# A change to a kernel

A Trainium2 kernel in raw Bass. Each change is traced through the code before it is run; then its result is given, and at the end why.

## The inputs

From the reference program:

~~~python
D_MODEL = 1024
BATCH = 1
SEQ = 256
DEPTH = 1
D_RNN = 1024
RNN_BLOCKS = 16
RNN_BLOCK = D_RNN // RNN_BLOCKS
CONV_W = 4
RGLRU_C = 8.0
N_HEADS = 8
HEAD_DIM = 64
V_DIM = 2 * HEAD_DIM
ATT_QK = N_HEADS * 2 * HEAD_DIM
ATT_V = N_HEADS * V_DIM
Q_BLOCK = 128
N_BRANCH = 2
D_IN = 2 * D_RNN + 2 * ATT_QK + ATT_V + N_BRANCH * D_MODEL
NUM_BUCKETS = 32
MAX_EXACT = NUM_BUCKETS // 2
MAX_DISTANCE = 128
N_EXPERTS = 32
TOP_K = 4
D_FF = D_MODEL
SWIGLU_LIMIT = 7.0
SWIGLU_ALPHA = 1.702
MOE_BLOCK = 128
EPS = 1e-6
NEG_INF = -1e30
kernel_name = 'hybrid_rglru_diffattn_moe_block'
_drawn_inputs = setup_inputs
def setup_inputs(seed: int = 0) -> dict:
    key = jax.random.key(seed)
    ks = jax.random.split(key, 32)
    L = DEPTH
    def nrm(k, shape, scale):
        return jax.random.normal(k, shape, jnp.float32) * scale
    a0 = jax.random.uniform(ks[9], (L, D_RNN), jnp.float32, 0.9, 0.999)
    return {
        'x': nrm(ks[0], (BATCH, SEQ, D_MODEL), 1.0),
        'norm_mix_g': 1.0 + nrm(ks[1], (L, D_MODEL), 0.05),
        'w_in': nrm(ks[2], (L, D_MODEL, D_IN), D_MODEL ** -0.5),
        'conv_w': nrm(ks[3], (L, CONV_W, D_RNN), CONV_W ** -0.5),
        'conv_b': nrm(ks[4], (L, D_RNN), 0.02),
        'w_rg_a': nrm(ks[5], (L, RNN_BLOCKS, RNN_BLOCK, RNN_BLOCK), RNN_BLOCK ** -0.5),
        'b_rg_a': nrm(ks[6], (L, RNN_BLOCKS, RNN_BLOCK), 0.02),
        'w_rg_x': nrm(ks[7], (L, RNN_BLOCKS, RNN_BLOCK, RNN_BLOCK), RNN_BLOCK ** -0.5),
        'b_rg_x': nrm(ks[8], (L, RNN_BLOCKS, RNN_BLOCK), 0.02),
        'lru_lambda': jnp.log(a0) - jnp.log1p(-a0),
        'diff_lambda_q1': nrm(ks[10], (L, HEAD_DIM), 0.1),
        'diff_lambda_k1': nrm(ks[11], (L, HEAD_DIM), 0.1),
        'diff_lambda_q2': nrm(ks[12], (L, HEAD_DIM), 0.1),
        'diff_lambda_k2': nrm(ks[13], (L, HEAD_DIM), 0.1),
        'subln_g': 1.0 + nrm(ks[14], (L, V_DIM), 0.05),
        'rel_bias_table': nrm(ks[15], (NUM_BUCKETS, N_HEADS), 0.3),
        'w_proj_rnn': nrm(ks[16], (L, D_RNN, D_MODEL), D_RNN ** -0.5),
        'w_proj_att': nrm(ks[17], (L, ATT_V, D_MODEL), ATT_V ** -0.5),
        'w_out': nrm(ks[18], (L, D_MODEL, D_MODEL), D_MODEL ** -0.5),
        'norm_ffn_g': 1.0 + nrm(ks[19], (L, D_MODEL), 0.05),
        'w_router': nrm(ks[20], (L, D_MODEL, N_EXPERTS), D_MODEL ** -0.5),
        'b_router': nrm(ks[21], (L, N_EXPERTS), 0.01),
        'w_gate_e': nrm(ks[22], (L, N_EXPERTS, D_MODEL, D_FF), D_MODEL ** -0.5),
        'b_gate_e': nrm(ks[23], (L, N_EXPERTS, D_FF), 0.02),
        'w_up_e': nrm(ks[24], (L, N_EXPERTS, D_MODEL, D_FF), D_MODEL ** -0.5),
        'b_up_e': nrm(ks[25], (L, N_EXPERTS, D_FF), 0.02),
        'w_down_e': nrm(ks[26], (L, N_EXPERTS, D_FF, D_MODEL), D_FF ** -0.5),
        'b_down_e': nrm(ks[27], (L, N_EXPERTS, D_MODEL), 0.02),
        'norm_final_g': 1.0 + nrm(ks[28], (D_MODEL,), 0.05),
    }
def setup_inputs(seed=0):
    import zlib
    import numpy as np
    out = dict(_drawn_inputs(seed))
    spreads = {}
    factors = {'b_rg_a': 20.541,
     'b_rg_x': 14.037,
     'diff_lambda_q1': 4.374,
     'b_gate_e': 6.717,
     'b_up_e': 8.0,
     'b_down_e': 6.354,
     'b_router': 2.73}
    for name, (base, spread) in spreads.items():
        noise = np.random.default_rng([zlib.crc32(name.encode()), seed]).standard_normal(out[name].shape)
        drawn = base * np.exp(spread * noise) if base else spread * noise
        out[name] = __import__('jax').numpy.asarray(drawn.astype(out[name].dtype))
    for name, factor in factors.items():
        out[name] = (out[name] * factor).astype(out[name].dtype)
    return out
~~~

## The kernel

This version passes the check below. Parts that the changes do not touch are left out, as marked.

~~~python
import math
from contextlib import ExitStack
import numpy as np
import concourse.bass as bass
from concourse import mybir
F32 = mybir.dt.float32
BF16 = mybir.dt.bfloat16
I32 = mybir.dt.int32
ALU = mybir.AluOpType
ACT = mybir.ActivationFunctionType
AX_X = mybir.AxisListType.X
P = 128
D = 1024
KC = D // P
T = 256
TT = T // P
H = 8
HD = 64
VD = 128
RB = 64
NBUCKET = 32
NE = 32
TOPK = 4
JB = 64
JOBS = 52
MORE = JOBS - NE
BODY = 5
RING = 5
CH = 512
NQ = 2
KQ = KC // NQ
DIFFS = 384
EPS = 1e-6
NEG = -1e30
LIMIT = 7.0
SWIGLU_ALPHA = 1.702
RGLRU_C = 8.0
LAM_INIT = 0.8 - 0.6 * math.exp(-0.3 * 0)
GELU_A = 0.044715
GELU_B = math.sqrt(2.0 / math.pi)
V_CONVW, V_CONVB, V_BA, V_BX, V_LAM, V_SUB, V_FFN = 0, 32, 40, 48, 56, 64, 65
NV = 73
MIX = ["xr", "v", "q", "k", "gr", "g0", "g1"]
COLUMN = {"xr": 0, "gr": D, "q": 2 * D, "k": 3 * D, "v": 4 * D, "g0": 5 * D, "g1": 6 * D}
STREAM = [(m, c) for m in MIX + ["prnn", "patt", "out"] for c in range(D // CH)]
UNITS = ([(m, c, b) for m, c in STREAM if m != "out" for b in range(2)]
         + [("out", c, t) for c in range(D // CH) for t in range(TT)])
def unit(name, n=0):
    return [i for i, (m, _, _) in enumerate(UNITS) if m == name][n]
def units_through(i):
    return max(u for u, (m, c, _) in enumerate(UNITS) if (m, c) == STREAM[i]) + 1
def bucket_onehot():
    out = np.zeros((NBUCKET + 1, DIFFS), np.float32)
    half = NBUCKET // 2
    for m in range(DIFFS):
        n = T - 1 - m
        if n < 0:
            b = NBUCKET
        elif n < half:
            b = n
        else:
            b = min(half + int(math.log(n / half) / math.log(128 / half) * half), NBUCKET - 1)
        out[b, m] = 1.0
    return out
SIGNALS = """gain_loaded gain_turned gain_ready x_loaded_0 x_loaded_1 vectors_loaded
block_diagonals_cleared block_diagonals_loaded onehot_loaded
rel_loaded lambda_vectors_loaded bias_vector_stored bias_tile_loaded router_loaded ffn_norm_loaded
final_norm_loaded
bias_rows_loaded down_biases_loaded x_again_loaded out_stored
identity_ready constants_ready bias_rows_cleared bias_row_terms triangle_ready job_tiles_cleared
x_squared x_ms x_std x_normed vectors_turned vectors_ready norm_turned norm_low_ready norm_high_ready
bias_vector_done bias_vector_ready lambda_sums_ready lambda_exps_ready softplus_in
softplus_exp softplus_ready conv_ready gates_done gates_out decay_ready multiplier_in
multiplier_ready scan_ready gelu_square gelu_in gelu_tanh rnn_ready
scores_done scores_ready exps_done weights_ready weights_turned weights_out head_done head_out
heads_squared heads_summed heads_ms heads_std att_ready merged mixed
unit_done unit_out projection_out router_scaled
# ... lines 78 to 81 left out
JOB_SIGNALS = """selection gathered_low gathered_high input_low input_high expert_onehot gate_done gate_clamped
sigmoid gate_ready up_done up_clamped activation activation_turned activation_out weighted_selection
scatter_turned scatter_ready half_used down_done output_half_out output_out scattered""".split()
def hybrid_block(nc, A, out):
    with ExitStack() as ctx:
        def sb(name, shape, dt=F32):
            return ctx.enter_context(nc.sbuf_tensor(name, shape, dt))
        def sem(name):
            return ctx.enter_context(nc.semaphore(name))
        WG = sb("w_gate_sb", [P, KC, D])
        WU = sb("w_up_sb", [P, KC, D])
        WD = sb("w_down_sb", [P, KC, D])
        wst = WD[:, :, :].rearrange("p a n -> p (a n)").rearrange("p (s k n) -> p s k n", s=2, k=KC)
        arena = sb("arena", [P, 12, 2048])
        def tile(n, a=KC, off=0, size=2048):
            return arena[:, n, off:off + size].rearrange("p (a b) -> p a b", a=a)
        hT = tile(0)
        hn = tile(1, TT)
        oT = tile(1)
        xrT = tile(2)
        xcT = tile(3)
        rT = tile(4)
        iT = tile(5)
        yrT = tile(6)
        onehot = arena[0:NBUCKET + 1, 6, 0:DIFFS]
        bias_vec = arena[0:H, 6, DIFFS:2 * DIFFS]
        blkd = tile(7, 16)
        qT = tile(7)
        osq = tile(7)
        orr = tile(8)
# ... lines 112 to 128 left out
        def rt(off, *shape):
            ap = arena[:, 11, off:off + math.prod(shape)]
            return ap.rearrange("p (a b) -> p a b", a=shape[0]) if len(shape) == 2 else ap
# ... lines 132 to 140 left out
        ident = sb("ident", [P, P])
# ... lines 142 to 146 left out
        gainT = sb("gainT", [P, KC])
        pv = sb("pv", [NV, P])
# ... lines 149 to 153 left out
        rel = sb("rel", [NBUCKET + 1, H])
        lamv = sb("lamv", [P, 4, HD])
        lam = sb("lam", [P, 8])
        small = sb("small", [P, TT, 8])
# ... lines 158 to 160 left out
        st = sb("st", [P, 2, 12])
# ... lines 162 to 174 left out
        edge = [ctx.enter_context(nc.psum_tensor(f"bank{i}", [P, 512], F32)) for i in (0, 1)]
        both = [ctx.enter_context(nc.psum_tensor(f"banks{i}", [P, 2, 512], F32)) for i in (2, 4)]
        last = [ctx.enter_context(nc.psum_tensor(f"bank{i}", [P, 512], F32)) for i in (6, 7)]
        bank = edge + [two[:, n, :] for two in both for n in range(2)] + last
        def halves(ps):
            return ps[:, :].rearrange("p (a b) -> p a b", a=2)
        def quarters(ps):
            return ps[:, :].rearrange("p (a b) -> p a b", a=4)
        slot_place = [bank[7][:, 0:NE], bank[0][:, 2 * NE:3 * NE]]
        scratch = nc.dram_tensor("bias_scratch", (H, DIFFS), F32, kind="Internal").ap()
        s = {n: sem(n) for n in SIGNALS}
        job = {n: sem(f"job_{n}") for n in JOB_SIGNALS}
        chunk_loaded = [sem("chunk_loaded_0"), sem("chunk_loaded_1")]
        half_loaded = [[sem(f"ring_{n}_loaded_{q}") for q in range(NQ)] for n in range(RING)]
        dve_order = sem("dve_order")
        def pair_slot(i, x):
            return (6 * i + x) % RING
        def pair_turn(it, i, x):
            return it * (6 * BODY // RING * 16) + 16 * ((6 * i + x) // RING + 1)
        def broadcast(a, shape):
            return bass.AP(a.tensor, a.offset, [[0, P], [1, shape]])
        block = ctx.enter_context(nc.Block())
        @block.sync
        def _(eng):
            for t in range(TT):
                eng.dma_start(hn[:, t, :], A["x"][0, t * P:(t + 1) * P, :]).then_inc(s[f"x_loaded_{t}"], 16)
            eng.dma_start(gain[:, :], A["norm_mix_g"].rearrange("l (c p) -> (l c) p", p=P)).then_inc(s["gain_loaded"], 16)
            def chunk(i):
                m, c = STREAM[i]
                if m in COLUMN:
                    w, col = A["w_in"][0], COLUMN[m] + c * CH
                else:
                    w, col = A[{"prnn": "w_proj_rnn", "patt": "w_proj_att", "out": "w_out"}[m]][0], c * CH
                if i >= 2:
                    eng.wait_ge(s["unit_done"], units_through(i - 2))
                eng.dma_start(wst[:, i % 2], w[:, col:col + CH].rearrange("(k p) n -> p k n", p=P)
                              ).then_inc(chunk_loaded[i % 2], 16)
            chunk(0)
            for r, a in ((V_CONVB, A["conv_b"]), (V_LAM, A["lru_lambda"])):
                eng.dma_start(pv[r:r + KC, :], a.rearrange("l (c p) -> (l c) p", p=P)).then_inc(s["vectors_loaded"], 16)
            eng.dma_start(pv[V_CONVW:V_CONVW + 4 * KC, :], A["conv_w"].rearrange("l w (c p) -> (l w c) p", p=P)
                          ).then_inc(s["vectors_loaded"], 16)
            for r, a in ((V_BA, A["b_rg_a"]), (V_BX, A["b_rg_x"])):
                eng.dma_start(pv[r:r + KC, :], a.rearrange("l (c b) d -> (l c) (b d)", b=2)
                              ).then_inc(s["vectors_loaded"], 16)
            eng.dma_start(pv[V_SUB:V_SUB + 1, :], A["subln_g"]).then_inc(s["vectors_loaded"], 16)
            eng.dma_start(pv[V_FFN:V_FFN + KC, :], A["norm_ffn_g"].rearrange("l (c p) -> (l c) p", p=P)
                          ).then_inc(s["vectors_loaded"], 16)
            eng.dma_start(rel[0:NBUCKET, :], A["rel_bias_table"]).then_inc(s["rel_loaded"], 16)
            eng.dma_start(onehot, A["bucket_onehot"]).then_inc(s["onehot_loaded"], 16)
            chunk(1)
            for n, name in enumerate(["diff_lambda_q1", "diff_lambda_k1", "diff_lambda_q2", "diff_lambda_k2"]):
                eng.dma_start(lamv[:, n, :], broadcast(A[name], HD)).then_inc(s["lambda_vectors_loaded"], 16)
            eng.wait_ge(s["block_diagonals_cleared"], 1)
            for g, name in enumerate(["w_rg_a", "w_rg_x"]):
                for half in range(2):
                    src = A[name][0].rearrange("(n b) c d -> b c n d", b=2)[half]
                    eng.dma_start(blkd[half * RB:(half + 1) * RB, g * KC:(g + 1) * KC, half * RB:(half + 1) * RB],
                                  src).then_inc(s["block_diagonals_loaded"], 16)
            eng.dma_start(wr[:, :, :], A["w_router"][0].rearrange("(k p) e -> p k e", p=P)
                          ).then_inc(s["router_loaded"], 16)
# ... lines 236 to 245 left out
            def expert_load(m, slot, q, expert):
                rows = D // NQ
                src = A[m][0][expert, q * rows:(q + 1) * rows, :].rearrange("a (p k) n -> p (a k) n", p=P)
                eng.dma_start(ring[slot][:, q * KQ:(q + 1) * KQ, :], src).then_inc(half_loaded[slot][q], 16)
            for i in range(4, len(STREAM)):
                chunk(i)
# ... lines 252 to 278 left out
            for q in range(NQ):
                eng.wait_ge(s["unit_done"], unit("out", 2 * q + 1) + 1)
                expert_load("w_down_e", 4, q, slice(0, 1))
            def expert_of(n):
                e = eng.value_load(jobi[0:1, n:n + 1] if isinstance(n, int) else jobi[0:1, bass.ds(n, 1)], min_val=0, max_val=NE - 1)
                return bass.ds(e, 1)
            def second_down(it, i, expert):
                for q in range(NQ):
                    eng.wait_ge(job["half_used"], it * (10 * BODY) + (10 * i + q + 1))
                    expert_load("w_down_e", pair_slot(i, 5), q, expert)
            def next_pair(it, i, first, second):
                for x, m, expert in ((6, "w_gate_e", first), (7, "w_up_e", first), (8, "w_gate_e", second),
                                     (9, "w_up_e", second), (10, "w_down_e", first)):
                    for q in range(NQ):
                        if x < 9:
                            eng.wait_ge(job["half_used"], it * (10 * BODY) + (10 * i + 2 * (x - 5) + q + 1))
                        elif q == 0:
                            eng.wait_ge(job["half_used"], it * (10 * BODY) + (10 * i + x))
                        else:
                            eng.wait_ge(job["down_done"], it * (2 * BODY) + (2 * i + x - 8))
                        expert_load(m, pair_slot(i, x), q, expert)
# ... lines 300 to 312 left out
            for t in range(TT):
                for half, ready in enumerate((s["fin_low"], s["fin_high"])):
                    eng.wait_ge(ready, t + 1)
                    eng.dma_start(out[0, t * P:(t + 1) * P, half * CH:(half + 1) * CH],
                                  result[:, t, half * CH:(half + 1) * CH]).then_inc(s["out_stored"], 16)
            eng.wait_ge(s["out_stored"], 16 * 2 * TT)
        @block.gpsimd
        def _(eng):
            eng.memset(ident[:, :], 0.0).then_inc(s["identity_ready"], 1)
            eng.wait_ge(s["identity_ready"], 1)
            eng.affine_select(out=ident[:, :], in_=ident[:, :], compare_op=ALU.not_equal, fill=1.0, base=0,
                              pattern=[[-1, P]], channel_multiplier=1).then_inc(s["identity_ready"], 1)
            eng.wait_ge(s["identity_ready"], 2)
            eng.memset(rel[NBUCKET:NBUCKET + 1, :], NEG).then_inc(s["constants_ready"], 1)
            eng.wait_ge(s["constants_ready"], 1)
            eng.memset(blkd[:, :, :], 0.0).then_inc(s["block_diagonals_cleared"], 1)
            eng.wait_ge(s["block_diagonals_cleared"], 1)
            eng.memset(ones[:, :], 1.0).then_inc(s["constants_ready"], 1)
            eng.wait_ge(s["constants_ready"], 2)
            eng.iota(iota_slot[:, :].rearrange("p (a b) -> p a b", a=2), [[0, 2], [1, JB]], base=1,
                     channel_multiplier=0, allow_small_or_imprecise_dtypes=True).then_inc(s["constants_ready"], 1)
            eng.wait_ge(s["constants_ready"], 3)
            eng.iota(iota_job[:, :], [[1, JOBS]], base=0, channel_multiplier=0,
                     allow_small_or_imprecise_dtypes=True).then_inc(s["constants_ready"], 1)
            eng.wait_ge(s["constants_ready"], 4)
            eng.iota(ecol[:, :], [[1, 1]], base=0, channel_multiplier=1,
                     allow_small_or_imprecise_dtypes=True).then_inc(s["constants_ready"], 1)
            eng.wait_ge(s["constants_ready"], 5)
            eng.memset(brow, 0.0).then_inc(s["bias_rows_cleared"], 1)
            eng.wait_ge(s["bias_rows_cleared"], 1)
            eng.wait_ge(s["decay_ready"], 2 * KC)
            eng.memset(ohj, 0.0).then_inc(s["job_tiles_cleared"], 1)
            eng.wait_ge(s["job_tiles_cleared"], 1)
            eng.wait_ge(s["weights_ready"], H)
            eng.wait_ge(s["bias_rows_loaded"], 16 * 6)
            eng.tensor_copy(bpart, brow).then_inc(s["bias_row_terms"], 1)
            eng.wait_ge(s["bias_row_terms"], 1)
            eng.tensor_tensor(brest[NE:2 * NE], brow[NE:2 * NE], bpart[NE:2 * NE], ALU.subtract)
            eng.tensor_tensor(brest[2 * NE:3 * NE], brow[2 * NE:3 * NE], bpart[2 * NE:3 * NE], ALU.subtract
                              ).then_inc(s["bias_row_terms"], 1)
            eng.wait_ge(s["bias_row_terms"], 2)
            eng.tensor_copy(bpart[NE:2 * NE], brest[NE:2 * NE])
            eng.tensor_copy(bpart[2 * NE:3 * NE], brest[2 * NE:3 * NE]).then_inc(s["bias_row_terms"], 1)
            eng.wait_ge(s["bias_row_terms"], 3)
            eng.tensor_tensor(brest[2 * NE:3 * NE], brest[2 * NE:3 * NE], bpart[2 * NE:3 * NE], ALU.subtract
                              ).then_inc(s["bias_row_terms"], 1)
            eng.wait_ge(s["bias_row_terms"], 4)
            eng.tensor_copy(bpart[2 * NE:3 * NE], brest[2 * NE:3 * NE]).then_inc(s["bias_row_terms"], 1)
            eng.wait_ge(s["bias_row_terms"], 5)
            eng.wait_ge(s["weights_turned"], H)
            eng.memset(tri, 1.0).then_inc(s["triangle_ready"], 1)
            eng.wait_ge(s["triangle_ready"], 1)
            eng.affine_select(out=tri, in_=tri, compare_op=ALU.is_ge, fill=0.0, base=0,
                              pattern=[[1, P]], channel_multiplier=-1).then_inc(s["triangle_ready"], 1)
        @block.scalar
        def _(eng):
            for t in range(TT):
                eng.wait_ge(s[f"x_loaded_{t}"], 16)
                eng.activation(tile(2 + t)[:, 0:4, :].rearrange("p a b -> p (a b)"), hn[:, t, :], ACT.Square,
                               scale=D ** -0.5, accum_out=small[:, t, 0:1]).then_inc(s["x_squared"], 1)
                eng.wait_ge(s["x_ms"], t + 1)
                eng.activation(small[:, t, 3:4], small[:, t, 2:3], ACT.Sqrt).then_inc(s["x_std"], 1)
            eng.wait_ge(s["gain_ready"], 1)
            for t in range(TT):
                eng.wait_ge(s["norm_turned"], 2 * t + 1)
                for c in range(KC // 2):
                    eng.activation(hT[:, c, t * P:(t + 1) * P], bank[2 + 2 * t][:, c * P:(c + 1) * P],
                                   ACT.Copy, scale=gainT[:, c:c + 1]
                                   ).then_inc(s["norm_low_ready"], 1)
            eng.wait_ge(s["softplus_in"], 1)
            eng.activation(sp[:, 1, :], sp[:, 0, :], ACT.Exp, scale=-1.0).then_inc(s["softplus_exp"], 1)
            eng.wait_ge(s["lambda_sums_ready"], 2)
            eng.activation(lam[:, 2:4], lam[:, 0:2], ACT.Exp).then_inc(s["lambda_exps_ready"], 1)
            def unit_out(u):
                m, c, b = UNITS[u]
                ps = bank[u % 2]
                f = 4 * c + 2 * b
                eng.wait_ge(s["unit_done"], u + 1)
                if m == "v":
                    ins = eng.activation(vS[:, b, c * CH:(c + 1) * CH], ps[:, :], ACT.Copy)
# ... lines 393 to 428 left out
            eng.wait_ge(s["multiplier_in"], 1)
            eng.activation(rT[:, :, :], rT[:, :, :], ACT.Sqrt).then_inc(s["multiplier_ready"], 1)
            def exps(h):
                b = h % 2
                eng.wait_ge(s["scores_ready"], h + 1)
                for n, (o, w) in enumerate(((0, 256), (256, 256), (512, 128), (640, 128))):
                    eng.activation(sc[:, b, o:o + w], sc[:, b, o:o + w], ACT.Exp, bias=st[:, b, n:n + 1],
                                   accum_out=st[:, b, 4 + n:5 + n]).then_inc(s["exps_done"], 1)
            def weights_out(h):
                if h >= 1:
                    eng.wait_ge(s["head_done"], h)
                eng.wait_ge(s["weights_turned"], h + 1)
                eng.activation(wT[:, :], bank[6][:, 0:384], ACT.Copy).then_inc(s["weights_out"], 1)
            def head_out(h):
                eng.wait_ge(s["head_done"], h + 1)
                eng.activation(oT[:, h, ::-1], bank[7][:, 0:T], ACT.Copy
                               ).then_inc(s["head_out"], 1)
            for step in range(12):
# ... lines 447 to 456 left out
                if step == 7:
                    eng.wait_ge(s["gelu_in"], 1)
                    eng.activation(xcT[:, :, :], xcT[:, :, :], ACT.Tanh, scale=GELU_B).then_inc(s["gelu_tanh"], 1)
            eng.wait_ge(s["head_out"], H)
            eng.activation(osq[:, :, :], oT[:, :, :], ACT.Square).then_inc(s["heads_squared"], 1)
            eng.wait_ge(s["heads_ms"], 4)
            eng.activation(orr[:, :, :], orr[:, :, :], ACT.Sqrt).then_inc(s["heads_std"], 1)
            def square(part, t, c, n, squared, junk):
                if n > 0:
                    eng.wait_ge(squared, n)
                eng.activation(junk, part, ACT.Square, scale=D ** -0.5,
                               accum_out=small[:, t, c:c + 1]).then_inc(squared, 1)
            def root(t, name):
                eng.wait_ge(s[f"{name}_ms"], t + 1)
                eng.activation(small[:, t, 3:4], small[:, t, 2:3], ACT.Sqrt).then_inc(s[f"{name}_std"], 1)
            def exps_of_logits(t):
                eng.wait_ge(s["top_ready"], t + 1)
                eng.activation(r_exp[:, t, :], r_log[:, t, :], ACT.Exp, bias=r_nmx[:, t:t + 1]
                               ).then_inc(s["route_exps"], 1)
# ... lines 476 to 495 left out
            def one_pair(it, i):
                def sigmoid(b):
                    n = it * (2 * BODY) + (2 * i + b + 1)
                    eng.wait_ge(job["gate_clamped"], n)
                    eng.wait_ge(job["gate_ready"], n)
                    eng.activation(sg, gm, ACT.Sigmoid, scale=SWIGLU_ALPHA).then_inc(job["sigmoid"], 1)
                def activation_out(b):
                    eng.wait_ge(job["activation_turned"], it * (2 * BODY) + (2 * i + b + 2))
                    eng.activation(avT[b], quarters(bank[0 if b else 3]), ACT.Copy).then_inc(job["activation_out"], 1)
                def output_out(b):
                    ps = bank[1 if b else 3]
                    eng.wait_ge(job["down_done"], it * (2 * BODY) + (2 * i + b + 1))
                    eng.activation(ys[1 - b][JB:P], ps[JB:P, :], ACT.Copy).then_inc(job["output_half_out"], 1)
                    eng.activation(ys[b][0:JB], ps[0:JB, :], ACT.Copy).then_inc(job["output_out"], 1)
# ... lines 510 to 532 left out
        @block.vector
        def _(eng):
            count = [0]
            def link(ins):
                count[0] += 1
                ins.then_inc(dve_order, 1)
                eng.wait_ge(dve_order, count[0])
            for t in range(TT):
                eng.wait_ge(s["x_squared"], t + 1)
                eng.tensor_scalar(small[:, t, 2:3], small[:, t, 0:1], EPS, None, ALU.add).then_inc(s["x_ms"], 1)
                eng.wait_ge(s["x_std"], t + 1)
                link(eng.reciprocal(small[:, t, 4:5], small[:, t, 3:4]))
                eng.tensor_scalar(hn[:, t, :], hn[:, t, :], small[:, t, 4:5], None, ALU.mult
                                  ).then_inc(s["x_normed"], 1)
                if t == 0:
                    eng.wait_ge(s["gain_turned"], 1)
                    eng.tensor_copy(gainT[:, :], bank[7][:, 0:KC]).then_inc(s["gain_ready"], 1)
            eng.wait_ge(s["gain_ready"], 1)
            for t in range(TT):
                eng.wait_ge(s["norm_turned"], 2 * t + 2)
                for c in range(KC // 2, KC):
                    eng.tensor_scalar(hT[:, c, t * P:(t + 1) * P], bank[3 + 2 * t][:, (c - 4) * P:(c - 3) * P],
                                      gainT[:, c:c + 1], None, ALU.mult
                                      ).then_inc(s["norm_high_ready"], 1)
            eng.wait_ge(s["vectors_turned"], 1)
            eng.tensor_copy(pvT[:, :], bank[7][:, 0:NV]).then_inc(s["vectors_ready"], 1)
            eng.wait_ge(s["bias_vector_done"], 1)
            eng.tensor_copy(bias_vec, bank[6][0:H, 0:DIFFS]).then_inc(s["bias_vector_ready"], 1)
            eng.wait_ge(s["vectors_ready"], 1)
            lruT = pvT[:, V_LAM:V_LAM + KC]
            eng.scalar_tensor_tensor(out=sp[:, 0, :], in0=lruT, scalar=-1.0, in1=lruT, op0=ALU.mult,
                                     op1=ALU.max).then_inc(s["softplus_in"], 1)
            link(eng.tensor_scalar(sp[:, 6, :], lruT, -1.0, 0.0, ALU.mult, ALU.max))
            eng.wait_ge(s["softplus_exp"], 1)
            link(eng.tensor_scalar(sp[:, 2, :], sp[:, 1, :], 2.0, None, ALU.add))
            link(eng.reciprocal(sp[:, 3, :], sp[:, 2, :]))
# ... lines 569 to 591 left out
                    def tap(w):
                        return pvT[:, V_CONVW + w * KC + c:V_CONVW + w * KC + c + 1]
# ... lines 594 to 659 left out
            def gated(u):
                m, c, b = UNITS[u]
                f = 4 * c + 2 * b
                g = iT if m == "prnn" else rT
                eng.wait_ge(s["unit_done"], u + 1)
                ins = eng.scalar_tensor_tensor(out=g[:, f:f + 2, :], in0=g[:, f:f + 2, :], scalar=1.0,
                                               in1=halves(bank[u % 2]), op0=ALU.add, op1=ALU.mult)
                ins.then_inc(s["projection_out"], 1)
                if m == "patt":
                    eng.wait_ge(s["projection_out"], u + 1 - unit("prnn"))
                    eng.tensor_tensor(iT[:, f:f + 2, :], iT[:, f:f + 2, :], rT[:, f:f + 2, :], ALU.add
                                      ).then_inc(s["merged"], 1)
# ... lines 672 to 696 left out
            def expert_onehot(n):
                eng.tensor_scalar(ohb, ones[:, 0:JB], ohj[:, n], None, ALU.mult).then_inc(job["expert_onehot"], 1)
            eng.wait_ge(s["merged"], 4)
            expert_onehot(slice(0, 1))
            def mean_square(t, name, count):
                eng.wait_ge(s[f"{name}_squared"], count)
                eng.tensor_scalar(small[:, t, 2:3], small[:, t, 0:1], small[:, t, 1:2], EPS, ALU.add, ALU.add
                                  ).then_inc(s[f"{name}_ms"], 1)
            def mix(n):
                c, t = divmod(n, TT)
                eng.wait_ge(s["unit_done"], unit("out", n) + 1)
                part = x2[:, t, c * CH:(c + 1) * CH]
                eng.scalar_tensor_tensor(out=part, in0=bank[n % 2][:, :], scalar=0.5, in1=part, op0=ALU.mult,
                                         op1=ALU.add).then_inc(s["mixed"], 1)
            def turned_out(t):
                eng.wait_ge(s["ffn_turned"], t + 3)
                eng.tensor_copy(xT[:, 4:8, t * P:(t + 1) * P], quarters(bank[2 + t])).then_inc(s["ffn_high_out"], 1)
            def top(t):
                eng.wait_ge(s["mixed_std"], t + 1)
                link(eng.reciprocal(small[:, t, 4:5], small[:, t, 3:4]))
                eng.wait_ge(s["logits_done"], t + 1)
                link(eng.scalar_tensor_tensor(out=r_log[:, t, :], in0=bank[0][:, t * NE:(t + 1) * NE],
                                              scalar=small[:, t, 4:5], in1=brb[:, :], op0=ALU.mult, op1=ALU.add))
                link(eng.max(r_max[:, t, :], r_log[:, t, :]))
# ... lines 721 to 733 left out
            def slots_in(t):
                eng.wait_ge(s["slots_done"], t + 1)
                eng.wait_ge(s["mask_ready"], t + 1)
                eng.tensor_tensor(jcol[:, t, 0:NE], slot_place[t], r_mask[:, t, :], ALU.mult
                                  ).then_inc(s["slot_columns_ready"], 1)
            def select(t, jobs):
                for b in range(2):
                    ins = eng.tensor_scalar(sel[:, t, b * JB:(b + 1) * JB], iota_slot[:, 0:JB], jcol[:, t, jobs[b]],
                                            small[:, t, 4:5], ALU.is_equal, ALU.mult)
                return ins
            def input_in(q, ps, done):
                scale = g2T[:, q, :].rearrange("p (c a) -> p c a", a=1).to_broadcast([P, KQ, P])
                eng.tensor_tensor(xgT[:, q * KQ:(q + 1) * KQ, :], quarters(ps), scale, ALU.mult).then_inc(done, 1)
# ... lines 747 to 811 left out
            turns = eng.value_load(jobi[0:1, JOBS:JOBS + 1], min_val=3, max_val=5)
            def one_pair(it, i, another=True):
                n = it * (2 * BODY) + 2 * i
                def column(m):
                    return bass.ds(n + m, 1)
                def gate_in(b):
                    eng.wait_ge(job["gate_done"], n + (b + 1))
                    eng.tensor_scalar(gm, bank[0][:, :], LIMIT, None, ALU.min).then_inc(job["gate_clamped"], 1)
                    eng.wait_ge(job["gate_clamped"], n + (b + 1))
                    eng.wait_ge(job["sigmoid"], n + (b + 1))
                    eng.tensor_tensor(gm, gm, sg, ALU.mult).then_inc(job["gate_ready"], 1)
                def up_in(b):
                    eng.wait_ge(job["up_done"], n + (b + 1))
                    eng.tensor_scalar(uc, bank[1][:, :], LIMIT, -LIMIT, ALU.min, ALU.max).then_inc(job["up_clamped"], 1)
                    eng.wait_ge(job["gate_ready"], n + (b + 2))
                    eng.wait_ge(job["up_clamped"], n + (b + 1))
                    eng.wait_ge(job["activation_turned"], n + (b + 1))
                    eng.scalar_tensor_tensor(out=av, in0=uc, scalar=1.0, in1=gm, op0=ALU.add, op1=ALU.mult
                                             ).then_inc(job["activation"], 1)
# ... lines 831 to 849 left out
                if another:
                    expert_onehot(column(2))
                    for q in range(NQ):
                        eng.wait_ge(job["gathered_high" if q else "gathered_low"], it * BODY + (i + 2))
                        input_in(q, bank[2], job["input_high" if q else "input_low"])
            with eng.Fori(0, turns) as it:
# ... lines 856 to 859 left out
            for t in range(TT):
# ... lines 861 to 865 left out
                mean_square(t, "result", 2 * t + 2)
                eng.wait_ge(s["result_std"], t + 1)
                eng.reciprocal(small[:, t, 4:5], small[:, t, 3:4]).then_inc(s["result_inverse"], 1)
                eng.wait_ge(s["result_inverse"], t + 1)
                eng.wait_ge(s["result_gained"], 2 * t + 2)
                eng.tensor_scalar(result[:, t, 0:CH], result[:, t, 0:CH], small[:, t, 4:5], None, ALU.mult
                                  ).then_inc(s["fin_low"], 1)
        @block.tensor
        def _(eng):
            eng.wait_ge(s["identity_ready"], 2)
            eng.wait_ge(s["gain_loaded"], 16)
            eng.transpose(bank[7][:, 0:KC], gain[:, :], ident[0:KC, 0:KC]).then_inc(s["gain_turned"], 1)
            def turn(src, t, ready, turned):
                for half in range(2):
                    eng.wait_ge(ready[half], t + 1)
                    for c in range(4):
                        f = 4 * half + c
                        ins = eng.transpose(bank[2 + 2 * t + half][:, c * P:(c + 1) * P], src[:, t, f * P:(f + 1) * P],
                                            ident[:, :])
                    ins.then_inc(turned, 1)
            for t in range(TT):
                turn(hn, t, [s["x_normed"]] * 2, s["norm_turned"])
            def product(u, rhs=None, lhsT=None, ready=None, between={}):
                m, c, b = UNITS[u]
                i = STREAM.index((m, c))
                if b == 0:
                    eng.wait_ge(chunk_loaded[i % 2], 16 * (i // 2 + 1))
                if u >= 2:
                    if u - 2 < unit("prnn"):
                        eng.wait_ge(s["unit_out"], u - 1)
                    elif u - 2 < unit("out"):
                        eng.wait_ge(s["projection_out"], u - 1 - unit("prnn"))
                    else:
                        eng.wait_ge(s["mixed"], u - 1 - unit("out"))
                w = wst[:, i % 2]
                ps = bank[u % 2]
                if rhs is not None:
                    for n in range(2):
                        for k in range(KC):
                            if ready is not None and n == 0:
                                eng.wait_ge(*ready(k))
                            ins = eng.matmul(ps[:, n * T:(n + 1) * T], w[:, k, (2 * b + n) * P:(2 * b + n + 1) * P],
                                             rhs[:, k, :], start=(k == 0), stop=(k == KC - 1))
                else:
                    for k in range(KC):
                        if k in between:
                            between[k]()
                        if ready is not None:
                            eng.wait_ge(*ready(k))
                        ins = eng.matmul(ps[:, :], lhsT[:, k, b * P:(b + 1) * P], w[:, k, :],
                                         start=(k == 0), stop=(k == KC - 1))
                ins.then_inc(s["unit_done"], 1)
            for n in range(4):
                product(unit("xr") + n, rhs=hT, ready=None if n else lambda k: (
                    (s["norm_low_ready"], KC // 2 + k + 1) if k < KC // 2 else (s["norm_high_ready"], k + 1)))
                if n == 0:
                    eng.wait_ge(s["gain_ready"], 1)
                    eng.wait_ge(s["vectors_loaded"], 16 * 7)
                    eng.transpose(bank[7][:, 0:NV], pv[:, :], ident[0:NV, 0:NV]).then_inc(s["vectors_turned"], 1)
                    eng.wait_ge(s["constants_ready"], 1)
                    eng.wait_ge(s["rel_loaded"], 16)
                    eng.wait_ge(s["onehot_loaded"], 16)
                    eng.matmul(bank[6][0:H, 0:DIFFS], rel[:, :], onehot, start=True, stop=True
                               ).then_inc(s["bias_vector_done"], 1)
            for n in range(4):
                product(unit("v") + n, lhsT=hT)
            eng.wait_ge(s["block_diagonals_loaded"], 64)
            for n in range(KC):
                eng.wait_ge(s["conv_ready"], min(n, 3) + 1)
                if n >= 6:
                    eng.wait_ge(s["gates_out"], n - 5)
                for b in range(2):
                    g, c = n // 4, 2 * (n % 4) + b
                    ins = eng.matmul(bank[2 + n % 6][:, b * T:(b + 1) * T], blkd[:, g * KC + c, :], xcT[:, c, :],
                                     start=True, stop=True)
                ins.then_inc(s["gates_done"], 1)
# ... lines 942 to 946 left out
            def scores(h):
                if h == 0:
                    eng.wait_ge(s["unit_out"], unit("k", 3) + 1)
                if h >= 2:
                    eng.wait_ge(s["scores_ready"], h - 1)
                half = [slice(0, HD), slice(HD, P)]
                for n in range(2):
                    eng.matmul(both[h % 2][:, n, 0:T], qT[half[n], h, 0:P], kT[half[n], h, :], start=True, stop=True)
                for n in range(2):
                    ins = eng.matmul(both[h % 2][:, n, T:T + P], qT[half[n], h, P:T], kT[half[n], h, 0:P],
                                     start=True, stop=True)
                ins.then_inc(s["scores_done"], 1)
            def turn_weights(h):
                eng.wait_ge(s["weights_ready"], h + 1)
                if h >= 1:
                    eng.wait_ge(s["weights_out"], h)
                eng.transpose(bank[6][:, 0:P], wm[:, 256:384], ident[:, :])
                eng.transpose(bank[6][:, P:2 * P], wm[:, 0:P], ident[:, :])
                eng.transpose(bank[6][:, 2 * P:3 * P], wm[:, P:2 * P], ident[:, :]).then_inc(s["weights_turned"], 1)
            def head(h):
                eng.wait_ge(s["weights_out"], h + 1)
                if h >= 1:
                    eng.wait_ge(s["head_out"], h)
                v = [vS[:, t, h * VD:(h + 1) * VD] for t in range(TT)]
                eng.matmul(bank[7][:, P:T], v[0], wT[:, 0:P], start=True, stop=True)
                eng.matmul(bank[7][:, 0:P], v[0], wT[:, P:T], start=True, stop=False)
                eng.matmul(bank[7][:, 0:P], v[1], wT[:, T:T + P], start=False, stop=True
                           ).then_inc(s["head_done"], 1)
# ... lines 975 to 984 left out
            eng.wait_ge(s["heads_squared"], 1)
            eng.wait_ge(s["constants_ready"], 5)
            for n in range(4):
                eng.matmul(bank[2 + n][:, :], ones[:, 0:P], osq[:, 2 * n:2 * n + 2, :].rearrange("p a b -> p (a b)"),
                           start=True, stop=True).then_inc(s["heads_summed"], 1)
            for n in range(1, 4):
                product(unit("prnn", n), rhs=yrT)
            for n in range(4):
                product(unit("patt", n), rhs=yaT, ready=None if n else lambda k: (s["att_ready"], k // 2 + 1))
            def turn_mixed(n):
                c, t = divmod(n, TT)
                eng.wait_ge(s["mixed"], n + 1)
                if c == 1:
                    eng.wait_ge(s["ffn_low_out"], t + 1)
                for k in range(4):
                    ins = eng.transpose(bank[2 + t][:, k * P:(k + 1) * P], x2[:, t, c * CH + k * P:c * CH + (k + 1) * P],
                                        ident[:, :])
                ins.then_inc(s["ffn_turned"], 1)
            def logits(t, c):
                eng.wait_ge(s["ffn_high_out" if c else "ffn_low_out"], t + 1)
                for k in range(4 * c, 4 * c + 4):
                    ins = eng.matmul(bank[0][:, t * NE:(t + 1) * NE], xT[:, k, t * P:(t + 1) * P], wr[:, k, :],
                                     start=(k == 0), stop=(k == KC - 1))
                if c == 1:
                    ins.then_inc(s["logits_done"], 1)
            def slots(t):
                eng.wait_ge(s["mask_ready"], t + 1)
                place = slot_place[t]
                for earlier in range(t):
                    eng.matmul(place, ones[:, 0:P], r_mask[:, earlier, :], start=(earlier == 0), stop=False)
                eng.matmul(place, tri, r_mask[:, t, :], start=(t == 0), stop=True).then_inc(s["slots_done"], 1)
            def open_sum(t, h):
                eng.matmul(bank[4 + 2 * t + h][:, :], ident[:, :], x2[:, t, h * CH:(h + 1) * CH],
                           start=True, stop=True, skip_group_check=True)
            def every_fourth(src, c):
                return src.rearrange("s (p c) -> s c p", c=KQ)[:, c, :]
            def gather(q, ps, t):
                for c in range(KQ):
                    ins = eng.matmul(ps[:, c * P:(c + 1) * P], every_fourth(x2[:, t, q * CH:(q + 1) * CH], c), sel[:, t, :],
                                     start=(t == 0 and c == 0), stop=(t == TT - 1), skip_group_check=True)
                return ins
            def logits_first():
                eng.wait_ge(s["router_scaled"], 1)
                logits(0, 0)
                logits(0, 1)
# ... lines 1030 to 1054 left out
            def pair(ps, lhsT, w, swap=0, **flags):
                for h in range(2):
                    b = h ^ swap
                    ins = eng.matmul(ps[b * JB:(b + 1) * JB, :], lhsT, w[:, h * CH:(h + 1) * CH], **flags)
                return ins
            def block_of(turned, k):
                return turned[:, k % 4, (k // 4) * JB:(k // 4 + 1) * JB]
            def contraction(it, i, x, b, ps, q):
                w = ring[pair_slot(i, x)]
                eng.wait_ge(half_loaded[pair_slot(i, x)][q], pair_turn(it, i, x))
                for k in range(q * KQ, (q + 1) * KQ):
                    ins = pair(ps, xgT[:, k, b * JB:(b + 1) * JB], w[:, k, :], start=(k == 0), stop=False)
                ins.then_inc(job["half_used"], 1)
            def down(it, i, x, b, ps, q):
                w = ring[pair_slot(i, x)]
                eng.wait_ge(half_loaded[pair_slot(i, x)][q], pair_turn(it, i, x))
                for k in range(q * KQ, (q + 1) * KQ):
                    ins = pair(ps, block_of(avT[b], k), w[:, k, :], swap=b, start=(k == 0), stop=(k == KC - 1))
                ins.then_inc(job["down_done" if q else "half_used"], 1)
            def add_bias(row, ps, done):
                pair(ps, ohb, bpart[:, row, :], start=False, stop=True).then_inc(job[done], 1)
            def turn_activation(ps):
                for c in range(4):
                    ins = eng.transpose(ps[:, c * P:(c + 1) * P], every_fourth(av, c), ident[:, :])
                ins.then_inc(job["activation_turned"], 1)
            def late_columns():
                for t in range(TT):
                    o = t * MORE
                    eng.matmul(bank[2][:, o:o + MORE], slotT[:, t * P:(t + 1) * P], ohj[0:NE, NE:JOBS],
                               start=True, stop=False)
                    eng.matmul(bank[2][:, o:o + MORE], ones[0:NE, 0:P], block64, start=False, stop=True)
                for t in range(TT):
                    o = (TT + t) * MORE
                    eng.matmul(bank[2][:, o:o + MORE], gateT[:, t * P:(t + 1) * P], ohj[0:NE, NE:JOBS],
                               start=True, stop=True)
                eng.matmul(bank[2][0:1, 256:256 + JOBS], ecol[:, :], ohj[0:NE, :], start=True, stop=True
                           ).then_inc(s["late_columns_done"], 1)
# ... lines 1092 to 1179 left out
_INS = ["x", "norm_mix_g", "w_in", "conv_w", "conv_b", "w_rg_a", "b_rg_a", "w_rg_x", "b_rg_x", "lru_lambda",
# ... lines 1181 to 1183 left out
def kernel(**inputs):
# ... lines 1185 to 1188 left out
    for name in _INS:
        a = np.ascontiguousarray(inputs[name])
        arrays[f"in_{name}"] = a
        args[name] = nc.dram_tensor(f"in_{name}", a.shape, mybir.dt.from_np(a.dtype), kind="ExternalInput").ap()
    arrays["in_bucket_onehot"] = bucket_onehot()
    args["bucket_onehot"] = nc.dram_tensor("in_bucket_onehot", (NBUCKET + 1, DIFFS), F32, kind="ExternalInput").ap()
    result = nc.dram_tensor("out_0", (1, T, D), F32, kind="ExternalOutput").ap()
# ... lines 1196 to 1199 left out
~~~

## The check

Each version is built for the chip and then run in the instruction-level simulator with its race detector on. The run must end, and the outputs must be finite and agree with the reference within bounds. A version can fail by a data race, a semaphore race, a deadlock, NaN or inf, wrong values, a read of memory that it has not written, or a refusal by the build. The simulator fills memory that was never written with NaN and refuses most reads of bytes that still belong to an earlier tile.

## Change 1, to the kernel above

~~~diff
--- before.py
+++ after.py
@@ -96,6 +96,7 @@
         def tile(n, a=KC, off=0, size=2048):
             return arena[:, n, off:off + size].rearrange("p (a b) -> p a b", a=a)
         hT = tile(0)
+        diag = arena[:, 8, 0:TT * P].rearrange("p (t n) -> p t n", t=TT)
         hn = tile(1, TT)
         oT = tile(1)
         xrT = tile(2)
@@ -207,8 +208,10 @@
                     w, col = A[{"prnn": "w_proj_rnn", "patt": "w_proj_att", "out": "w_out"}[m]][0], c * CH
                 if i >= 2:
                     eng.wait_ge(s["unit_done"], units_through(i - 2))
-                eng.dma_start(wst[:, i % 2], w[:, col:col + CH].rearrange("(k p) n -> p k n", p=P)
-                              ).then_inc(chunk_loaded[i % 2], 16)
+                src = w[:, col:col + CH].rearrange("(k p) n -> p k n", p=P)
+                for k in ((0, KC // 2) if i == 0 else (0,)):
+                    part = slice(k, k + KC // 2 if i == 0 else KC)
+                    eng.dma_start(wst[:, i % 2, part, :], src[:, part, :]).then_inc(chunk_loaded[i % 2], 16)
             chunk(0)
             for r, a in ((V_CONVB, A["conv_b"]), (V_LAM, A["lru_lambda"])):
                 eng.dma_start(pv[r:r + KC, :], a.rearrange("l (c p) -> (l c) p", p=P)).then_inc(s["vectors_loaded"], 16)
@@ -366,6 +369,8 @@
                               pattern=[[1, P]], channel_multiplier=-1).then_inc(s["triangle_ready"], 1)
         @block.scalar
         def _(eng):
+            eng.wait_ge(s["identity_ready"], 2)
+            eng.activation(st[:, 0, 3:4], ident[:, 0:1], ACT.Sqrt)
             for t in range(TT):
                 eng.wait_ge(s[f"x_loaded_{t}"], 16)
                 eng.activation(tile(2 + t)[:, 0:4, :].rearrange("p a b -> p (a b)"), hn[:, t, :], ACT.Square,
@@ -542,18 +547,18 @@
                 eng.tensor_scalar(small[:, t, 2:3], small[:, t, 0:1], EPS, None, ALU.add).then_inc(s["x_ms"], 1)
                 eng.wait_ge(s["x_std"], t + 1)
                 link(eng.reciprocal(small[:, t, 4:5], small[:, t, 3:4]))
-                eng.tensor_scalar(hn[:, t, :], hn[:, t, :], small[:, t, 4:5], None, ALU.mult
-                                  ).then_inc(s["x_normed"], 1)
+                if t == 0:
+                    eng.wait_ge(s["identity_ready"], 2)
+                eng.tensor_scalar(diag[:, t, :], ident[:, :], small[:, t, 4:5], None, ALU.mult).then_inc(s["x_normed"], 1)
                 if t == 0:
                     eng.wait_ge(s["gain_turned"], 1)
                     eng.tensor_copy(gainT[:, :], bank[7][:, 0:KC]).then_inc(s["gain_ready"], 1)
             eng.wait_ge(s["gain_ready"], 1)
             for t in range(TT):
                 eng.wait_ge(s["norm_turned"], 2 * t + 2)
-                for c in range(KC // 2, KC):
-                    eng.tensor_scalar(hT[:, c, t * P:(t + 1) * P], bank[3 + 2 * t][:, (c - 4) * P:(c - 3) * P],
-                                      gainT[:, c:c + 1], None, ALU.mult
-                                      ).then_inc(s["norm_high_ready"], 1)
+                scale = gainT[:, KC // 2:KC].rearrange("p (c a) -> p c a", a=1).to_broadcast([P, KC // 2, P])
+                eng.tensor_tensor(hT[:, KC // 2:KC, t * P:(t + 1) * P], quarters(bank[3 + 2 * t]), scale, ALU.mult
+                                  ).then_inc(s["norm_high_ready"], 1)
             eng.wait_ge(s["vectors_turned"], 1)
             eng.tensor_copy(pvT[:, :], bank[7][:, 0:NV]).then_inc(s["vectors_ready"], 1)
             eng.wait_ge(s["bias_vector_done"], 1)
@@ -875,21 +880,20 @@
             eng.wait_ge(s["identity_ready"], 2)
             eng.wait_ge(s["gain_loaded"], 16)
             eng.transpose(bank[7][:, 0:KC], gain[:, :], ident[0:KC, 0:KC]).then_inc(s["gain_turned"], 1)
-            def turn(src, t, ready, turned):
+            for t in range(TT):
+                eng.wait_ge(s[f"x_loaded_{t}"], 16)
+                eng.wait_ge(s["x_normed"], t + 1)
                 for half in range(2):
-                    eng.wait_ge(ready[half], t + 1)
                     for c in range(4):
                         f = 4 * half + c
-                        ins = eng.transpose(bank[2 + 2 * t + half][:, c * P:(c + 1) * P], src[:, t, f * P:(f + 1) * P],
-                                            ident[:, :])
-                    ins.then_inc(turned, 1)
-            for t in range(TT):
-                turn(hn, t, [s["x_normed"]] * 2, s["norm_turned"])
+                        ins = eng.matmul(bank[2 + 2 * t + half][:, c * P:(c + 1) * P], hn[:, t, f * P:(f + 1) * P],
+                                         diag[:, t, :], start=True, stop=True)
+                    ins.then_inc(s["norm_turned"], 1)
             def product(u, rhs=None, lhsT=None, ready=None, between={}):
                 m, c, b = UNITS[u]
                 i = STREAM.index((m, c))
                 if b == 0:
-                    eng.wait_ge(chunk_loaded[i % 2], 16 * (i // 2 + 1))
+                    eng.wait_ge(chunk_loaded[i % 2], 16 * (i // 2 + (1 if i % 2 else 2)))
                 if u >= 2:
                     if u - 2 < unit("prnn"):
                         eng.wait_ge(s["unit_out"], u - 1)
@@ -915,18 +919,29 @@
                         ins = eng.matmul(ps[:, :], lhsT[:, k, b * P:(b + 1) * P], w[:, k, :],
                                          start=(k == 0), stop=(k == KC - 1))
                 ins.then_inc(s["unit_done"], 1)
-            for n in range(4):
-                product(unit("xr") + n, rhs=hT, ready=None if n else lambda k: (
-                    (s["norm_low_ready"], KC // 2 + k + 1) if k < KC // 2 else (s["norm_high_ready"], k + 1)))
-                if n == 0:
-                    eng.wait_ge(s["gain_ready"], 1)
-                    eng.wait_ge(s["vectors_loaded"], 16 * 7)
-                    eng.transpose(bank[7][:, 0:NV], pv[:, :], ident[0:NV, 0:NV]).then_inc(s["vectors_turned"], 1)
-                    eng.wait_ge(s["constants_ready"], 1)
-                    eng.wait_ge(s["rel_loaded"], 16)
-                    eng.wait_ge(s["onehot_loaded"], 16)
-                    eng.matmul(bank[6][0:H, 0:DIFFS], rel[:, :], onehot, start=True, stop=True
-                               ).then_inc(s["bias_vector_done"], 1)
+            for first in (0, KC // 2):
+                eng.wait_ge(chunk_loaded[0], 32 if first else 16)
+                for u in range(2):
+                    for n in range(2):
+                        for k in range(first, first + KC // 2):
+                            if u == n == 0:
+                                eng.wait_ge(s["norm_high_ready"] if first else s["norm_low_ready"],
+                                            TT if first else KC // 2 + k + 1)
+                            f = 2 * u + n
+                            ins = eng.matmul(bank[u][:, n * T:(n + 1) * T], wst[:, 0, k, f * P:(f + 1) * P], hT[:, k, :],
+                                             start=(n == 0 and k == 0), stop=(k == KC - 1), skip_group_check=True)
+                    if first:
+                        ins.then_inc(s["unit_done"], 1)
+            eng.wait_ge(s["gain_ready"], 1)
+            eng.wait_ge(s["vectors_loaded"], 16 * 7)
+            eng.transpose(bank[7][:, 0:NV], pv[:, :], ident[0:NV, 0:NV]).then_inc(s["vectors_turned"], 1)
+            eng.wait_ge(s["constants_ready"], 1)
+            eng.wait_ge(s["rel_loaded"], 16)
+            eng.wait_ge(s["onehot_loaded"], 16)
+            eng.matmul(bank[6][0:H, 0:DIFFS], rel[:, :], onehot, start=True, stop=True
+                       ).then_inc(s["bias_vector_done"], 1)
+            for n in range(2, 4):
+                product(unit("xr") + n, rhs=hT)
             for n in range(4):
                 product(unit("v") + n, lhsT=hT)
             eng.wait_ge(s["block_diagonals_loaded"], 64)
~~~

### Trace

**Step 1. The hunks, in order.**
- `diag`: a new view of arena slot 8, columns 0 to 255, shape [128, 2, 128].
- `chunk`: stream 0 becomes two DMAs of four k-tiles each, both adding 16 to `chunk_loaded[0]`. Other streams stay one DMA.
- Scalar: an added Sqrt from `ident[:, 0:1]` into `st[:, 0, 3:4]`, with no increment, after `identity_ready` 2.
- Vector: `hn` is no longer normalised in place. `diag[:, t, :]` is written instead and raises `x_normed`. The four high-half evacuations become one `tensor_tensor` per t, so `norm_high_ready` ends at 2.
- Tensor: the transposes of `hn` become matmuls with `diag` into banks 2 to 5.
- `product`: new thresholds on `chunk_loaded`.
- Units 0 and 1 of `xr` become an interleaved k-split loop on banks 0 and 1; the vector and bias products move behind it.

**Step 2. Does `diag` overlap another live tile?** In the printed lines slot 8 also holds `orr`, used after all heads. `blkd = tile(7, 16)` is 16 × 128 = 2048 columns, so it ends inside slot 7. The Square junk goes to `tile(2 + t)`, slots 2 and 3. Some aliases are left out, so slot 8's other owners cannot all be listed. `diag` is written by the line raising `x_normed` and first read after `eng.wait_ge(s["x_normed"], t + 1)`. No printed early writer of slot 8 conflicts.

**Step 3. The added Sqrt.** `ident` is finished at `identity_ready` 2, and its values are 0 and 1, so the root is finite. The next printed use of `st` is in the softmax, where `exps` reads `bias=st[:, b, n:n + 1]` after `scores_ready`. Scalar's queue is strict FIFO by the Trainium skill's PSUM page, and many later Scalar increments reach Vector before that tile is reused. It waits only on GpSimd's first two instructions, which wait on nothing else, so no cycle forms.

**Step 4. The normalisation by matmul.** The stationary operand `hn[:, t, f*P:(f+1)*P]` is [token, feature], and the moving `diag[:, t, :]` is [token, token]. The product is [feature, token], each column scaled by 1/rms of its token, which equals the old transpose of the normalised rows. The removed `hn` write took with it the indirect proof that `hn` had landed, but `eng.wait_ge(s[f"x_loaded_{t}"], 16)` restores a direct one. The removed `ready` waits become the `x_normed` wait. `norm_turned` still rises by one per half: 1, 2 for t=0 and 3, 4 for t=1, matching 2t+1 and 2t+2. `start=True` in each of four column groups clears bits only; the finished columns keep their data and nothing accumulates later.

The reciprocal is held by `link` before `diag` reads `small[:, t, 4:5]`. Vector waits for `identity_ready` once, at t=0, which covers t=1.

**Step 5. The broadcast evacuation.** `quarters(bank[3 + 2*t])` is [128, 4, 128], the scale is [128, 4, 1] broadcast to the same shape, and the output is `hT[:, 4:8, ...]`. One input is in PSUM and one in SBUF, inside the one-PSUM-input rule for Vector. `gainT` is guarded by `gain_ready`. The consumer waits for `norm_high_ready` at TT = 2, equal to the new total. This closes.

**Step 6. Accumulation in units 0 and 1.** For u=0: n=0, k=0 has `start=True` and clears bank 0's bits. Columns 0 to 255 then add through k=3. For n=1, k=0 the flag is false, and columns 256 to 511 have clear bits, so it overwrites and then adds. The second pass, k=4 to 7, adds to both halves. The same happens in bank 1 for u=1. Nothing else with `start` touches those banks in between, since norms use 2 to 5 and the gain transpose uses bank 7. Values are right if the weights have landed.

`norm_low_ready` is awaited at 5, 6, 7, 8 for k=0 to 3; its total is 8, and reaching 4+k+1 means token half 1 of tile k is out. `unit_done` becomes 1 after u=0's second pass and 2 after u=1's. Unit 2 later waits `unit_out` 1 and unit 3 waits 2, so reuse of banks 0 and 1 stays guarded.

**Step 7. Totals on `chunk_loaded`.** Even streams: i=0 needs 32, i=2 needs 16 × (1+2) = 48, i=4 needs 64. Increments total 32 after stream 0 and then 16 each, so they match. Odd streams: i=1 needs 16, i=3 needs 32, also matching. Stream 2's DMA waits `unit_done` at `units_through(0)` = 2, which follows the Tensor wait for 32, so only stream 0 has two transfers in flight on this semaphore.

**Step 8. Does 16 mean the first half of stream 0?** Sync runs, for i=0, k=0 and k=4:
`eng.dma_start(wst[:, i % 2, part, :], src[:, part, :]).then_inc(chunk_loaded[i % 2], 16)`.
No wait stands between them. Tensor then does `eng.wait_ge(chunk_loaded[0], 32 if first else 16)` with first=0, and reads `wst[:, 0, 0:4, ...]`.

Each transfer spans 128 partitions, so 16 engines each post one increment for each transfer. The Trainium skill's DMA page says completion is not FIFO per issuing engine, and that two DMAs in flight sharing one semaphore can let such a wait pass before the earlier has fully landed. For instance, 12 increments from the first and 4 from the second make 16 while four engines still owe data to k-tiles 0 to 3.

**Step 9. Could something else order it?** Other Tensor waits before this point are `x_normed`, `gain_loaded` and `norm_low_ready`. None is raised by stream 0's transfers; `gain_loaded` is another DMA on the same queue, which proves nothing about chunk 0. The x transfers have their own semaphore per t, and ring halves use `half_loaded[slot][q]`, one per half. `vectors_loaded` is shared by seven transfers but awaited only at its total, 16 × 7. No line closes this wait, and the k=0 to 3 weights have no other guard.

**Step 10. The moved products.** The `pv` transpose and bias matmul keep their waits (`gain_ready`, `vectors_loaded`, `constants_ready`, `rel_loaded`, `onehot_loaded`) and banks 7 and 6. Vector reaches them after the high evacuations, which do not depend on the moved block, so no cycle appears.

**Step 11. Weighing.** The arithmetic, totals and bank use hold. The one fault is the partial wait at 16 on `chunk_loaded[0]`, which increments from either of two unordered DMAs can meet. It is present in the program whatever the timing; an early read of `wst` would be its consequence on some schedules. The forecast is a semaphore race, with some chance that the checker takes the two transfers of one queue as ordered.

Verdict before the run: it fails with a semaphore race (chance of passing: 13 in 100).

### Result

The version failed with a semaphore race.

~~~text
SemaphoreRace: PE (I-2553) waits for semaphore $224 chunk_loaded_0 >= 16, which can be met by SP (I-55) (incremented it to 16) and also by SP (I-56) (incremented it to 32): on hardware the wait may pass after either.
~~~

## Trying a fix

Step 8 found this fault. PE I-2553 is Tensor's wait for 16 on `chunk_loaded[0]` before k-tiles 0 to 3; SP I-55 and I-56 are stream 0's two transfers. The repair must give the first transfer its own semaphore, which keeps the split; waiting for 32 would lose it.

~~~diff
--- before.py
+++ after.py
@@ -187,4 +187,5 @@
         job = {n: sem(f"job_{n}") for n in JOB_SIGNALS}
         chunk_loaded = [sem("chunk_loaded_0"), sem("chunk_loaded_1")]
+        opening_loaded = sem("opening_loaded")
         half_loaded = [[sem(f"ring_{n}_loaded_{q}") for q in range(NQ)] for n in range(RING)]
         dve_order = sem("dve_order")
@@ -212,5 +213,6 @@
                 for k in ((0, KC // 2) if i == 0 else (0,)):
                     part = slice(k, k + KC // 2 if i == 0 else KC)
-                    eng.dma_start(wst[:, i % 2, part, :], src[:, part, :]).then_inc(chunk_loaded[i % 2], 16)
+                    loaded = opening_loaded if i == 0 and k == 0 else chunk_loaded[i % 2]
+                    eng.dma_start(wst[:, i % 2, part, :], src[:, part, :]).then_inc(loaded, 16)
             chunk(0)
             for r, a in ((V_CONVB, A["conv_b"]), (V_LAM, A["lru_lambda"])):
@@ -894,5 +896,5 @@
                 i = STREAM.index((m, c))
                 if b == 0:
-                    eng.wait_ge(chunk_loaded[i % 2], 16 * (i // 2 + (1 if i % 2 else 2)))
+                    eng.wait_ge(chunk_loaded[i % 2], 16 * (i // 2 + 1))
                 if u >= 2:
                     if u - 2 < unit("prnn"):
@@ -921,5 +923,5 @@
                 ins.then_inc(s["unit_done"], 1)
             for first in (0, KC // 2):
-                eng.wait_ge(chunk_loaded[0], 32 if first else 16)
+                eng.wait_ge(chunk_loaded[0] if first else opening_loaded, 16)
                 for u in range(2):
                     for n in range(2):
~~~

Each wait at 16 now has one transfer that can meet it. Stream 2 adds to `chunk_loaded[0]` only after `unit_done` 2, hence after the second wait, so `product` needs 32 for stream 2 and 48 for stream 4. One more semaphore is taken; number 224 plus the later ones printed should stay below 256. A hidden fault in the left-out owners of slot 8 or `st` is the remaining risk, and a small one. Chance of passing: 88 in 100.

The patched version passed the check.

The run confirms that a separate semaphore for the first transfer satisfies the check; the patched version was not run on a chip. The try's "must" was too strong: giving the second transfer the separate semaphore would also keep the split. The patch cures the fault. It keeps both halves of the split and the early start on k-tiles 0 to 3, adds no wait, and costs one more semaphore. The restored `16 * (i // 2 + 1)` in `product` was tested only together with the other hunks. The printed code shows no second place to mend.

## Why change 1 failed

The deciding rule is on the Trainium skill's DMA page: when two DMAs in flight share a semaphore, engine completions of the later one can fill the count awaited for the earlier. Before the change stream 0 was one DMA, so 16 meant all of it.

A chip would be exposed too: the page reports stale reads measured on trn2 from this pattern. This kernel on a chip: not run.

The trace in hindsight. The forecast before the first run was right. Step 8 decided it, and step 9 closed off other guards. Step 4 errs on one harmless point: removing the `hn` write did not remove the indirect proof that `hn` had landed, since `x_normed` still follows `x_std`, `x_ms` and `x_squared`, and Scalar waits for `x_loaded` before its Square. Step 9's list of Tensor's other waits leaves out `identity_ready` and `x_loaded`, neither of which stream 0's transfers raise, so its conclusion stands. Recounted for the failing version, `chunk_loaded[0]` needs 32, 48, 64 for streams 0, 2, 4; in the patched version it needs 16, 32, 48. In both, `norm_low_ready` ends at 8 and `norm_high_ready` at 2. Step 2 rested partly on left-out lines for slot 8's other owners. Step 11's doubt, whether the two transfers of one queue count as ordered for this wait, is settled by the message: they do not. The patched version keeps `diag`, the added Sqrt, the k-split accumulation and the broadcast evacuation, so the check accepts those.

To carry over. When one DMA is split so that a consumer can start on the first part, look at every increment of the awaited semaphore that the wait does not count. Each must be ordered after the wait, or after the increments that the wait counts. Where that fails, a partial count does not name a transfer, and the part needs its own semaphore or an ordering; a wait for the total of all the transfers in flight has no such fault.
